# A change to a kernel

A Trainium2 kernel in Tile. Each change is traced through the code before it is run; then its result is given, and at the end why.

## The inputs

From the reference program:

~~~python
D_MODEL = 1024
BATCH = 1
SEQ = 256
DEPTH = 1
CTX_LEN = 256
GRID_W = 64
EPS = 1e-6
ML_WIDTH = D_MODEL // 2
ML_HEADS = 4
ML_HEAD_DIM = ML_WIDTH // ML_HEADS
ML_CHUNK = 128
GLA_WIDTH = D_MODEL - ML_WIDTH
GLA_HEADS = 4
GLA_DV = GLA_WIDTH // GLA_HEADS
GLA_KEY_WIDTH = GLA_WIDTH // 2
GLA_DK = GLA_KEY_WIDTH // GLA_HEADS
GLA_RANK = 16
GLA_TAU = 16.0
GLA_CHUNK = 64
CONV_W = 3
MIX_WIDTH = ML_WIDTH + GLA_WIDTH
PROJ_WIDTHS = (ML_WIDTH, ML_WIDTH, ML_WIDTH, ML_WIDTH, 4 * ML_HEADS,
               GLA_KEY_WIDTH, GLA_KEY_WIDTH, GLA_WIDTH, GLA_WIDTH, 2 * GLA_RANK)
P_TOTAL = sum(PROJ_WIDTHS)
PEER_HEADS = 8
PEER_NKEYS = 128
PEER_EXPERTS = PEER_NKEYS * PEER_NKEYS
PEER_TOPK = 16
PEER_QDIM = 256
PEER_BLOCK = 128
DEPTH_2 = 2
HEAD_DIM = 64
ROPE_THETA = 10000.0
ATTN_SCALE = HEAD_DIM ** -0.5
Q_BLOCK = 128
ATT_WIDTH = D_MODEL // 2
ATT_HEADS = ATT_WIDTH // HEAD_DIM
ATT_KV_HEADS = ATT_HEADS // 4
ATT_GROUP = ATT_HEADS // ATT_KV_HEADS
NA_WIDTH = D_MODEL // 4
def setup_inputs(seed=0):
    out = dict(first_inputs(seed))
    for name, value in second_inputs(seed + 1).items():
        if name != "x":
            out[name + "_2"] = value
    return out
def setup_inputs(seed=0):
    import zlib
    import numpy as np
    out = dict(_drawn_inputs(seed))
    spreads = {}
    factors = {'norm1_g': 7.104,
     'ml_norm_g': 28.588,
     'gla_alpha_b': 6.839,
     'gla_norm_g': 8.0,
     'norm2_g': 6.04,
     'norm_f_g': 2.727,
     'ctx_2': 3.488,
     'norm_gain_2': 8.0,
     'b_mod_2': 4.913,
     'att_q_gain_2': 8.0,
     'att_k_gain_2': 8.0,
     'pool_scale_2': 8.0,
     'na_q_gain_2': 8.0,
     'na_k_gain_2': 8.0,
     'na_rpb_2': 26.56}
    for name, (base, spread) in spreads.items():
        noise = np.random.default_rng([zlib.crc32(name.encode()), seed]).standard_normal(out[name].shape)
        drawn = base * np.exp(spread * noise) if base else spread * noise
        out[name] = jnp.asarray(drawn.astype(out[name].dtype))
    for name, factor in factors.items():
        out[name] = (out[name] * factor).astype(out[name].dtype)
    return out
~~~

## The kernel

This version passes the check below. Parts that the changes do not touch are left out, as marked.

~~~python
from contextlib import ExitStack
import numpy as np
import concourse.bass as bass
import concourse.tile as tile
from concourse import mybir
F32 = mybir.dt.float32
F32R = mybir.dt.float32r
I32 = mybir.dt.int32
U32 = mybir.dt.uint32
AF = mybir.ActivationFunctionType
ALU = mybir.AluOpType
AX = mybir.AxisListType
PSUM = bass.MemoryType.PSUM
EPS = 1e-6
P = 128
T = 256
D = 1024
# ... lines 18 to 31 left out
class Builder:
    def __init__(self, tc, A, out, dbg=None, stop=None):
        self.tc, self.nc, self.A, self.out = tc, tc.nc, A, out
# ... lines 35 to 38 left out
    def load(self, pool, shape, name, src=None, eng=None, dtype=F32, **kw):
        t = pool.tile(shape, dtype, name=name, **kw)
        (eng or self.nc.scalar).dma_start(t, self.A[name] if src is None else src)
        return t
    def rsqrt(self, pool, v, n, scale, eps, tag, mul=None):
        nc = self.nc
        x = pool.tile([P, n], F32, name=f"rsx_{tag}", tag=f"rsx_{tag}")
        y = pool.tile([P, n], F32, name=f"rsy_{tag}", tag=f"rsy_{tag}")
        t = pool.tile([P, n], F32, name=f"rst_{tag}", tag=f"rst_{tag}")
        nc.vector.tensor_scalar(x, v, scale, eps, op0=ALU.mult, op1=ALU.add)
        nc.vector.tensor_scalar(y.bitcast(I32), x.bitcast(I32), 1, None, op0=ALU.logical_shift_right)
        nc.vector.tensor_scalar(y.bitcast(I32), y.bitcast(I32), -1.0, float(0x5F3759DF),
                                op0=ALU.mult, op1=ALU.add)
        nc.vector.tensor_scalar(x, x, -0.5, None, op0=ALU.mult)
        for _ in range(3):
            nc.vector.tensor_mul(t, y, y)
            nc.vector.tensor_mul(t, t, x)
            nc.vector.scalar_tensor_tensor(y, t, 1.5, y, op0=ALU.add, op1=ALU.mult)
        if mul is not None:
            nc.vector.tensor_scalar(y, y, mul, None, op0=ALU.mult)
        return y
    def piece(self, src, split=True, low=None):
        nc = self.nc
        raw = self.st.tile([P, 1024], F32, name="raw", tag="raw", bufs=4)
        nc.sync.dma_start(raw, src)
        if not split:
            return raw
        H = self.st.tile([P, 1024], F32R, name="wH", tag="wH", bufs=self.nsplit)
        L = self.st.tile([P, 1024], F32R, name="wL", tag="wL", bufs=self.nsplit)
        nc.scalar.copy(H, raw)
        (low or nc.vector).tensor_sub(L, raw, H.bitcast(F32))
        for g, n in self.side:
            for _ in range(n):
# ... lines 72 to 78 stand in the diff
        gens = [g for g, _ in self.side]
        self.side = []
        while gens:
            for g in list(gens):
                try:
                    next(g)
                except StopIteration:
                    gens.remove(g)
    def mm3(self, ps, a, b, start, stop):
        mm = self.nc.tensor.matmul
        mm(ps, a[0], b[1], start=start, stop=False)
        mm(ps, a[0], b[0], start=False, stop=False)
        mm(ps, a[1], b[0], start=False, stop=stop)
    def acc(self, shape=(P, 512), name="acc"):
        return self.pp.tile(list(shape), F32, name=name, tag="acc", bufs=4)
    def ps(self, shape=(P, 512), name="ps"):
        return self.pp.tile(list(shape), F32, name=name, tag="ps", bufs=4)
    def proj_tok(self, src, h, cols, n=512):
        kk = 1024 // n
        out = [self.acc((P, n)) for _ in cols]
        np_ = 8 // kk
        for j in range(np_):
            H, L = self.piece(src[j])
            for o, c in zip(out, cols):
                for k in range(kk):
                    kg = j * kk + k
                    self.mm3(o, (h[0][:, kg, c:c + P], h[1][:, kg, c:c + P]),
                             (H[:, k * n:(k + 1) * n], L[:, k * n:(k + 1) * n]),
                             kg == 0, kg == 7)
        return out
    def proj_T(self, src, h, spans, n=512):
        kk = 1024 // n
        out = [self.acc((P, c1 - c0)) for c0, c1 in spans]
        for j in range(8 // kk):
            H, L = self.piece(src[j])
            for b, (o, (c0, c1)) in enumerate(zip(out, spans)):
                for k in range(kk):
                    kg = j * kk + k
                    s = k * n + b * P
                    self.mm3(o, (H[:, s:s + P], L[:, s:s + P]),
                             (h[0][:, kg, c0:c1], h[1][:, kg, c0:c1]), kg == 0, kg == 7)
        return out
    def cond(self, name):
        nc = self.nc
# ... lines 123 to 130 stand in the diff
        b = self.mp.tile([1, 512], F32, name="brow", tag="brow")
        nc.scalar.dma_start(b, brow)
        for j in range(4):
            raw = self.piece(src[j], split=False)
            for kk in range(2):
                k = 2 * j + kk
                g = 32 * (k % 4)
                nc.tensor.matmul(ps[g:g + 32], cond[:, k], raw[:, kk * 512:(kk + 1) * 512],
                                 start=k < 4, stop=k >= 4, tile_position=(0, g))
            if j == 0:
# ... lines 141 to 150 stand in the diff
    def mod_cols(self, dst, m, c):
        nc = self.nc
        ps = self.ps((P, 4, 2), name="mcps")
        for b in range(4):
            nc.tensor.matmul(ps[:, b, :], m[:, b * P:(b + 1) * P], self.sel2, start=True, stop=True)
        nc.vector.tensor_copy(dst[:, 4 * c:4 * c + 4, :], ps)
    def mod_row(self, dst, m, i):
        ps = self.ps(name="mrps")
        self.nc.tensor.matmul(ps, self.sel2[:, i:i + 1].to_broadcast([P, P]), m, start=True, stop=True)
        self.nc.scalar.copy(dst, ps)
    def rms_unit(self, pool, x, tag):
        nc = self.nc
        ss = pool.tile([P, 2], F32, name="nss", tag="nss", bufs=2)
        xn = pool.tile([P, 2, D], F32, name="nxn", tag="nxn", bufs=1)
        nc.scalar.activation(xn[:, 0], x[:, 0], AF.Square, accum_out=ss[:, 0:1])
        nc.vector.scalar_tensor_tensor(xn[:, 1], x[:, 1], 1.0, x[:, 1], op0=ALU.mult, op1=ALU.mult,
                                       accum_out=ss[:, 1:2])
        r = self.rsqrt(pool, ss, 2, 1.0 / D, EPS, "n")
        nc.vector.tensor_scalar(xn[:, 0], x[:, 0], r[:, 0:1], None, op0=ALU.mult)
        nc.scalar.activation(xn[:, 1], x[:, 1], AF.Copy, scale=r[:, 1:2])
        return xn
    def flips(self, xn):
        for kp in range(4):
            ps = self.ps((P, 2, T), name="nps")
            for tb in range(2):
                for kk in range(2):
                    k = 2 * kp + kk
                    self.nc.tensor.transpose(ps[:, kk, tb * P:(tb + 1) * P], xn[:, tb, k * P:(k + 1) * P],
                                             self.ident)
            yield kp, ps
    def affine(self, pool, src, k, A, B, h, c0):
        nc = self.nc
        d0, d1 = h[0][:, k, c0:c0 + T], h[1][:, k, c0:c0 + T]
        hf = pool.tile([P, T], F32, name="nhf", tag="nhf", bufs=4)
        nc.scalar.activation(d0, src, AF.Identity, scale=A(k), bias=B(k))
        nc.vector.tensor_scalar(hf, src, A(k), B(k), op0=ALU.mult, op1=ALU.add)
        (nc.gpsimd if k % 2 else nc.vector).tensor_sub(d1, hf, d0.bitcast(F32))
    def norm_T(self, pool, x, A, B, h, c0, tag):
        for kp, ps in self.flips(self.rms_unit(pool, x, tag)):
            for kk in range(2):
                self.affine(pool, ps[:, kk], 2 * kp + kk, A, B, h, c0)
    def build(self):
        with ExitStack() as es:
# ... lines 194 to 199 left out
            self.g2 = b1.enter_context(self.tc.tile_pool(name="b1", bufs=1, side="right")).tile(
                [P, D], F32, name="g2row")
            with self.stream(2) as self.st:
                self.mixers()
            if self.stop == "mix":
                return b1.close()
            with self.stream(3) as self.st:
                self.peer()
                b1.close()
# ... lines 209 to 211 left out
    def consts(self):
        cp, nc = self.cp, self.nc
        self.ident = self.load(cp, [P, P], "ident")
        self.sel2 = self.load(cp, [P, 2], "sel2")
        self.ones2 = self.load(cp, [1, 32], "ones2")
        self.cd, self.cd2 = self.cond("cond"), self.cond("cond2")
# ... lines 218 to 241 stand in the diff
        for c in range(2):
            cols = [c0 + tb * P for _, c0, _, _ in parts for tb in range(2)]
            out = self.proj_tok(src[c], h, cols)
            i = 0
            for x, c0, g, _ in parts:
                for tb in range(2):
                    t = pool.tile([P, 512], F32, name="aot", tag="aot", bufs=2)
                    nc.vector.tensor_mul(t, out[i], g[:, c * 512:(c + 1) * 512])
# ... lines 250 to 276 stand in the diff
                                               op0=ALU.add, op1=ALU.mult)
                for k in range(4 * c, 4 * c + 4):
# ... lines 279 to 323 stand in the diff
        def conv(dst, ps, b, lat, ctx):
            w = lambda j: cw[:, b, j:j + 1]
            y = mx.tile([P, 512], F32, name="cvy", tag="cvy", bufs=2)
            n = T + (T if ctx else 0)
            nc.scalar.activation(y[:, :n], ps[:, :n], AF.Copy, scale=w(1))
            segs = [(0, T, 64)] + ([(T, 512, T)] if ctx else [])
            for s, e, l in segs:
                yv = y[:, s:e].rearrange("p (r l) -> p r l", l=l)
                pv = ps[:, s:e].rearrange("p (r l) -> p r l", l=l)
                nc.vector.scalar_tensor_tensor(yv[:, :, 1:], pv[:, :, :l - 1], w(0), yv[:, :, 1:],
# ... lines 334 to 340 stand in the diff
        o = self.proj_T(A["w_mq"], h, [L] * 4)
        for b in range(4):
            conv(self.qT[:, b], o[b], b, True, False)
        self.v1 = mx.tile([P, 4, 4, P + 1], F32, name="v1")
        nc.gpsimd.memset(self.v1[:, :, :, P:], 1.0)
        o = self.proj_tok(A["w_mv"], h, four)
# ... lines 347 to 378 stand in the diff
        ab = self.load(gp, [P, 2, 2], "alpha_b")
        gg = self.load(gp, [P, 512], "gla_g", src=A["gla_g"].to_broadcast([P, 512]))
        gm = self.load(gp, [P, 2, P], "gla_mask")
        reset = gp.tile([P, 513], F32, name="reset")
        nc.gpsimd.memset(reset, 1.0)
        nc.gpsimd.memset(reset[:, 0::64], 0.0)
        AT = [gp.tile([P, 2, 2, P], F32, name=f"gAT{hh}") for hh in range(2)]
# ... lines 386 to 401 stand in the diff
                                             initial=0.0, op0=ALU.mult, op1=ALU.add)
                yield
                c64 = lambda a, n: a.to_broadcast([P, n, 64])
                dq = gp.tile([P, T], F32, name="dq", tag="dq", bufs=2)
                nc.vector.tensor_sub(f3(dq), b3[:, 0:4], c64(b3[:, 0:4, rp:rp + 1], 4))
                de = gp.tile([P, 512], F32, name="de", tag="de", bufs=2)
                nc.vector.tensor_sub(f3(de), c64(b3[:, :, ep:ep + 1], 8), b3)
                ex = gp.tile([P, 3, T], F32, name="gex", tag="gex", bufs=2)
                nc.scalar.activation(ex[:, 0], dq, AF.Exp, scale=1.0 / 16)
                nc.scalar.activation(ex[:, 1], dq, AF.Exp, scale=-1.0 / 16)
                nc.scalar.activation(ex[:, 2], b[:, 0:T], AF.Exp, scale=1.0 / 16)
                nc.scalar.activation(de, de, AF.Exp, scale=1.0 / 16)
                Dk = gp.tile([P, 8], F32, name="gD", tag="gD", bufs=2)
                nc.scalar.activation(Dk[:, :, None], b3[:, :, ep:ep + 1], AF.Exp, scale=1.0 / 16)
                yield
                q, k = self.gqT[:, blk], self.gkT[:, blk]
                qt[d, blk] = gp.tile([P, T], F32, name=f"qt{d}{blk}")
                kt[d, blk] = gp.tile([P, T], F32, name=f"kt{d}{blk}")
                qs[d, blk] = gp.tile([P, T], F32, name=f"qs{d}{blk}")
                nc.vector.scalar_tensor_tensor(qt[d, blk], q, 0.125, ex[:, 0], op0=ALU.mult, op1=ALU.mult)
                nc.vector.tensor_mul(kt[d, blk], k[:, 0:T], ex[:, 1])
# ... lines 423 to 428 stand in the diff
                ks = gp.tile([P, 4, P], F32, name="ks", tag="ks", bufs=2)
                nc.scalar.copy(ks, tp)
                S = gp.tile([P, 4, P], F32, name=f"SS{d}{blk}")
                SS[d, blk] = S
                order = [4, 5, 6, 7, 0, 1, 2, 3] if d == 0 else [7, 6, 5, 4, 3, 2, 1, 0]
                prev = None
                for i, c in enumerate(order[:7]):
                    r0 = 64 * (c % 2)
                    sp = self.ps((P, P), name="stps")
                    for hh in range(2):
                        hd = 2 * blk + hh
                        nc.tensor.matmul(sp[64 * hh:64 * hh + 64], ks[r0:r0 + 64, c // 2, 64 * hh:64 * hh + 64],
                                         self.gv[r0:r0 + 64, c // 2, hd * P:(hd + 1) * P],
                                         start=True, stop=True, tile_position=(r0, 64 * hh))
                    nxt = order[i + 1]
                    cur = S[:, nxt] if i >= 3 else gp.tile([P, P], F32, name="Srun", tag=f"Srun{d}{blk}", bufs=2)
                    if prev is None:
                        nc.vector.tensor_copy(cur, sp)
                    else:
                        nc.vector.scalar_tensor_tensor(cur, prev, Dk[:, c:c + 1], sp, op0=ALU.mult, op1=ALU.add)
# ... lines 449 to 459 stand in the diff
                for d in range(2):
                    for blk in range(2):
                        nc.tensor.matmul(ap[:, d, blk], kt[d, blk][r0:r0 + 64, t0:t0 + P],
                                         qt[d, blk][r0:r0 + 64, t0:t0 + P], start=True, stop=True)
                for d in range(2):
                    nc.vector.copy_predicated(AT[hh][:, d],
                                              gm[:, d:d + 1, :].bitcast(U32).to_broadcast([P, 2, P]), ap[:, d])
                op = self.acc((P, 2, P), name="glo")
                for blk in range(2):
                    hd = 2 * blk + hh
                    for d in range(2):
                        nc.tensor.matmul(op[:, blk], AT[hh][:, d, blk], self.gv[:, tb, hd * P:(hd + 1) * P],
                                         start=(d == 0), stop=False, skip_group_check=True)
                    for d in range(2):
                        for c in (2 * tb, 2 * tb + 1):
                            o0 = 64 * (c % 2)
                            nc.tensor.matmul(op[o0:o0 + 64, blk], qs[d, blk][r0:r0 + 64, c * 64:(c + 1) * 64],
                                             SS[d, blk][r0:r0 + 64, c], start=False, stop=(d == 1),
# ... lines 478 to 491 stand in the diff
            nc.scalar.copy(ig[32 * d:32 * d + 4], self.xg[64 + 32 * d:68 + 32 * d])
        b = lp.tile([64, 512], F32, name="mlb")
        r = ls
        one = lp.tile([64, 1], F32, name="mlone")
        nc.gpsimd.memset(one, 1.0)
        um = lp.tile([P, 512], F32, name="um")
        def scan(dst, src, op):
            lo, hi = slice(0, 32), slice(32, 64)
            o2, o5 = (lambda q, n: one[q].to_broadcast([32, n])), 512
            nc.vector.tensor_tensor_scan(dst[lo, T:], o2(lo, T), src[lo, T:], initial=0.0,
                                         op0=ALU.mult, op1=op)
            nc.vector.tensor_tensor_scan(dst[lo, :T], o2(lo, T), src[lo, :T], initial=dst[lo, 511:512],
                                         op0=ALU.mult, op1=op)
            nc.vector.tensor_tensor_scan(dst[hi, ::-1], o2(hi, o5), src[hi, ::-1], initial=0.0,
                                         op0=ALU.mult, op1=op)
        scan(b, ls, ALU.add)
# ... lines 508 to 511 left out
        tp = self.ps((P, 4, P), name="umtp")
        for tb in range(4):
# ... lines 514 to 518 left out
        hml = lp.tile([P, 2, 4, P], F32, name="hml")
        yield
        for h in range(4):
            sT = []
            for half in range(2):
                s = self.ps((P, 2, T), name="mlsps")
                for i in range(2):
                    sb = 2 * half + i
                    nc.tensor.matmul(s[:, i], self.kT[:, h, sb * P:(sb + 1) * P], self.qT[:, h],
                                     start=True, stop=True)
                sT.append(s)
            rb = self.ps((P, 2, T), name="rbps")
            E = []
            for d in range(2):
                nc.tensor.matmul(rb[:, d], self.ident[0:64, 32 * d + h:32 * d + h + 1].to_broadcast([64, P]),
                                 r[:, 0:T], start=True, stop=True)
                e = lp.tile([P, 4, T], F32, name="mlE", tag="mlE", bufs=2)
                for sb in range(4):
                    t0, t1 = {(0, 1): (0, P), (1, 0): (P, T)}.get((sb, d), (0, T))
                    u = umT[:, sb, 32 * d + h:32 * d + h + 1]
                    if sb >= 2:
                        nc.scalar.activation(e[:, sb], rb[:, d], AF.Exp, scale=-1.0, bias=u)
                        continue
                    dg = slice(sb * P, (sb + 1) * P)
                    nc.vector.tensor_scalar(e[:, sb, dg], rb[:, d, dg], u, 0.0, op0=ALU.subtract, op1=ALU.max)
                    nc.scalar.activation(e[:, sb, dg], e[:, sb, dg], AF.Exp, scale=-1.0)
                    nc.vector.tensor_mul(e[:, sb, dg], e[:, sb, dg], mask[:, d])
# ... lines 546 to 554 stand in the diff
            for tb in range(2):
                o = self.acc((P, 2, P + 1), name="mlo")
                for d in range(2):
                    sbs = [2, 3] + ([0] if d == 0 and tb == 0 else [1] if d == 1 and tb == 1 else [0, 1])
                    for i, sb in enumerate(sbs):
                        nc.tensor.matmul(o[:, d], E[d][:, sb, tb * P:(tb + 1) * P], self.v1[:, sb, h],
                                         start=(i == 0), stop=(i == len(sbs) - 1))
                dn = lp.tile([P, 2, 1], F32, name="mldn", tag="mldn", bufs=3)
                nc.scalar.activation(dn, o[:, :, P:], AF.Abs)
                nc.vector.tensor_tensor(dn[:, :, 0], dn[:, :, 0], en[:, tb, h::32], op=ALU.max)
                nc.vector.reciprocal(dn, dn)
# ... lines 566 to 573 stand in the diff
        t_ = lambda shape, name, dt=F32, bufs=1: pool.tile(shape, dt, name=name, tag=name, bufs=bufs)
        vals, idx = t_([P, 8, 2, 16], "tkv"), t_([P, 8, 2, 16], "tki", U32)
        for r in range(16):
            v, ix, s = vals[:, r // 2, r % 2], idx[:, r // 2, r % 2], S[:, r]
            V.max(v[:, 0:8], s)
            V.max_index(ix[:, 0:8], v[:, 0:8], s)
            V.match_replace(s, v[:, 0:8], s, -3.0e38)
            yield
            V.max(v[:, 8:16], s)
            V.max_index(ix[:, 8:16], v[:, 8:16], s)
            yield
# ... lines 585 to 587 left out
        yield
        cand, ec = t_([P, 8, NC], "tkc"), t_([P, 8, NC], "tke")
        for dst, src in ((cand, vals), (ec, xf)):
# ... lines 591 to 628 left out
        V.tensor_tensor(g, g, sm.to_broadcast([P, 8, 16]), op=ALU.mult)
        yield
        ps = self.ps((P, 3, P), name="tkps")
# ... lines 632 to 634 left out
    def peer(self):
        nc, tc, A = self.nc, self.tc, self.A
        with ExitStack() as es:
            pool = lambda name, s=es, **kw: s.enter_context(
                tc.tile_pool(name=name, bufs=1, reuse_waits="tile", **kw))
            pe = pool("peer")
            self.iota = self.load(pe, [P, P], "iota", src=A["iota"].to_broadcast([P, P]))
            sel = pe.tile([P, 3, T], F32, name="sel")
            ata = pool("ATa").tile([P, 64, T], F32, name="ATa")
            eh = ExitStack()
            hp = pool("h2", eh, side="right")
            h2 = [hp.tile([P, 8, T], F32R, name=f"h2T{i}") for i in range(2)]
            with tc.tile_pool(name="np2", bufs=1, reuse_waits="tile") as npool:
                self.norm_T(npool, self.x, lambda k: self.a2[:, k:k + 1], lambda k: self.m2[:, 0, k, 0:1],
                            h2, 0, "n2")
            def u_tile(i1, at):
                H, L = self.piece(A["u"][i1], low=nc.gpsimd if i1 < 64 and i1 % 2 else None)
# ... lines 652 to 656 left out
            with tc.tile_pool(name="tk", bufs=1, reuse_waits="tile") as tk:
                S = [tk.tile([P, 16, P], F32, name=f"S{tb}") for tb in range(2)]
                with tc.tile_pool(name="qk", bufs=1, reuse_waits="tile") as qk:
# ... lines 660 to 671 left out
                gens = [self.topk(tk, tb, S[tb], sel) for tb in range(2)]
# ... lines 673 to 677 left out
                for i1 in range(64):
                    u_tile(i1, ata[:, i1])
                    for _ in range(2):
                        next(it, None)
                for _ in it:
                    pass
# ... lines 684 to 686 left out
            eh.close()
            self.dbg("sel", sel)
            with tc.tile_pool(name="oh", bufs=1, reuse_waits="tile", side="right") as op:
                self.mp = op
                neg = op.tile([P, 2, T], F32, name="nsel")
                nc.vector.tensor_scalar(neg, sel[:, 0::2], -1.0, None, op0=ALU.mult)
                def mods():
                    for l in range(2):
                        for c in range(4):
                            yield from self.mod2(l, c)
                mods = mods()
# ... lines 698 to 718 stand in the diff
                                                op=ALU.mult)
            out = [self.acc(name="vacc") for _ in range(4)]
            with tc.tile_pool(name="vw", bufs=1, reuse_waits="tile", side="right") as vp:
                for i1 in range(128):
                    w = (ata if i1 < 64 else atb)[:, i1 % 64]
                    WH = vp.tile([P, T], F32R, name="WH", tag="WH", bufs=3)
                    WL = vp.tile([P, T], F32R, name="WL", tag="WL", bufs=3)
                    nc.scalar.copy(WH, w)
                    nc.gpsimd.tensor_sub(WL, w, WH.bitcast(F32))
                    H, L = self.piece(A["v"][i1])
                    for tb in range(2):
                        for dh in range(2):
                            c = slice(tb * P, (tb + 1) * P)
                            d = slice(dh * 512, (dh + 1) * 512)
                            self.mm3(out[2 * tb + dh], (WH[:, c], WL[:, c]), (H[:, d], L[:, d]),
                                     i1 == 0, i1 == 127)
                for tb in range(2):
                    for dh in range(2):
                        d = slice(dh * 512, (dh + 1) * 512)
                        t = vp.tile([P, 512], F32, name="vtmp", tag="vtmp", bufs=2)
                        nc.vector.tensor_mul(t, out[2 * tb + dh], self.g2[:, d])
# ... lines 740 to 744 left out
    def block2(self):
        nc, tc, A = self.nc, self.tc, self.A
        with ExitStack() as es:
            bp = es.enter_context(tc.tile_pool(name="b2", bufs=1))
            self.mp = bp
            with tc.tile_pool(name="nf", bufs=1) as nf:
                row = self.load(nf, [P, D], "normf", src=A["normf"].to_broadcast([P, D]))
                ss = nf.tile([P, 2], F32, name="fss")
                sq = nf.tile([P, 2, D], F32, name="fsq")
# ... lines 754 to 765 left out
    def layer(self, l, bp, ng, rope):
        nc, tc, A = self.nc, self.tc, self.A
# ... lines 768 to 771 left out
        four, tbs = [0, P, 2 * P, 3 * P], list(range(nb))
# ... lines 773 to 775 left out
        with tc.tile_pool(name="lq", bufs=1) as lq:
            new = lambda name, shape, dt=F32: lq.tile(shape, dt, name=name)
            qs = new("qs", [P, 8, nt], F32R)
            kk = [new(f"k{i}", [P, 2, 512], F32R) for i in range(2)]
# ... lines 780 to 783 left out
            with tc.tile_pool(name="lh", bufs=1, side="right") as lh:
                h = [lh.tile([P, 8, 512], F32R, name=f"b2h{i}") for i in range(2)]
                with tc.tile_pool(name="ln", bufs=1, side="right") as ln:
# ... lines 787 to 789 left out
                with tc.tile_pool(name="lt", bufs=1, side="right") as lt:
                    self.project(l, lt, h, rope, nb, nt, qs, kk, nqs, nk, av, nv, bz, ag, bn)
            gates = []
            with tc.tile_pool(name="lm", bufs=1, side="right") as lm:
                self.mp = lm
                gp = bp
                for i in range(1 if last else 2):
                    gates.append(gp.tile([P, D], F32, name=f"gate{i}", tag=f"gate{i}"))
# ... lines 798 to 805 left out
            with tc.tile_pool(name="la", bufs=1, side="right") as la:
                self.attend(l, la, nt, qs, kk, nqs, nk, av, nv, bz, ag, bn, cat)
            self.dbg(f"cat{l}", cat)
        with tc.tile_pool(name="lc", bufs=1) as lc:
# ... lines 810 to 822 left out
    def project(self, l, lt, h, rope, nb, nt, qs, kk, nqs, nk, av, nv, bz, ag, bn):
        nc, A = self.nc, self.A
        W = A["w_in_2"][l]
        four, cols = [0, P, 2 * P, 3 * P], [i * P for i in range(nb)]
        gr = self.load(lt, [P, 6, 64], "gains", src=A["gains"][l:l + 1].to_broadcast([P, 6, 64]))
# ... lines 828 to 831 left out
        def rms(parts, raws):
            n = sum(p[2] for p in parts)
            ss = lt.tile([P, 32], F32, name="hss2", tag="hss2", bufs=2)
            o = 0
            for i, c0, nh, _ in parts:
                sq = lt.tile([P, 512], F32, name="hsq2", tag="hsq2", bufs=2)[:, :nh * 64]
# ... lines 838 to 858 left out
        def gain(v, nh, i):
# ... lines 860 to 916 left out
        for c, dst in ((3, ag), (4, bn)):
            for b, o in enumerate(self.proj_T(W[c], h, [(0, nt)] * 4)):
                nc.scalar.activation(dst[:, b], o, AF.Silu)
    def attend(self, l, la, nt, qs, kk, nqs, nk, av, nv, bz, ag, bn, cat):
        nc, A = self.nc, self.A
        bias = self.load(la, [P, 2, 4, T], "na_bias", src=A["na_bias"][l])
# ... lines 923 to 943 left out
        def softmax_T(q, kH, kL, n, bi, dst):
# ... lines 945 to 955 left out
            tp = self.ps((P, n // P, P), name="tps")
# ... lines 957 to 1001 left out
def _pieces(w, n=512):
    m, kk = w.shape[1] // n, 1024 // n
# ... lines 1004 to 1017 left out
    o2 = np.zeros((1, 32), f)
# ... lines 1019 to 1021 left out
    two = lambda a, b: np.ascontiguousarray(np.stack([a.reshape(D), b.reshape(D)], -1).reshape(8, P, 2).transpose(1, 0, 2))
# ... lines 1023 to 1027 left out
    wm, gb, lw = np.zeros((D, P), f), np.zeros((P, 1), f), np.zeros((P, 2, T), f)
# ... lines 1029 to 1082 left out
    row, cl = t // 64, t % 64
# ... lines 1084 to 1100 left out
def kernel(**inputs):
# ... lines 1102 to 1105 left out
    arrays, A = {}, {}
    for name, a in arrs.items():
        a = np.ascontiguousarray(a)
        arrays[f"in_{name}_dram"] = a
        A[name] = nc.dram_tensor(f"in_{name}_dram", a.shape, mybir.dt.from_np(a.dtype), kind="ExternalInput").ap()
# ... lines 1111 to 1115 left out
~~~

## The check

Each version is built for the chip and then run in the instruction-level simulator with its race detector on. The run must end, and the outputs must be finite and agree with the reference within bounds. A version can fail by a data race, a semaphore race, a deadlock, NaN or inf, wrong values, a read of memory that it has not written, or a refusal by the build. The simulator fills memory that was never written with NaN and refuses most reads of bytes that still belong to an earlier tile. Tile gives a tile its slot at its first write; tiles of one tag take their slots in the order in which the code first writes them, while other ready work may be reordered; a deadlock over slots is found when the kernel is built.

## Change 1, to the kernel above

~~~diff
--- before.py
+++ after.py
@@ -72,7 +72,7 @@
                 next(g, None)
         return H, L
     def stream(self, nsplit):
-        self.nsplit, self.side = nsplit, []
+        self.nsplit, self.side, self.nmod = nsplit, [], 1
         p = self.tc.tile_pool(name="stream", bufs=1, reuse_waits="tile")
         return p
     def finish(self):
@@ -123,8 +123,12 @@
         raw = self.load(self.cp, [P, 8, 2], name)
         c = self.cp.tile([P, 8, 32], F32, name=name + "P")
         nc.gpsimd.memset(c, 0.0)
-        nc.scalar.activation(c[:, :, 0:2], raw, AF.Silu)
+        self.silu2(c[:, :, 0:2], raw, raw)
+        nc.vector.tensor_scalar(c[:, :, 0:2], c[:, :, 0:2], 0.5, None, op0=ALU.mult)
         return c
+    def silu2(self, dst, src, x):
+        self.nc.scalar.activation(dst, src, AF.Tanh, scale=0.5)
+        self.nc.vector.scalar_tensor_tensor(dst, dst, 1.0, x, op0=ALU.add, op1=ALU.mult)
     def mod_gen(self, cond, src, brow, got):
         nc = self.nc
         ps = self.ps(name="modps")
@@ -141,10 +145,10 @@
                 nc.tensor.matmul(ps[0:32], self.ones2, b, start=False, stop=False, tile_position=(0, 0))
             if j < 3:
                 yield
-        m = self.mp.tile([P, 512], F32, name="modP", tag="modP", bufs=2)
+        m = self.mp.tile([P, 512], F32, name="modP", tag="modP", bufs=self.nmod)
         nc.vector.tensor_copy(m, ps)
+        yield
         got(m)
-        yield
     def mod_chunk(self, cond, src, brow, got):
         for _ in self.mod_gen(cond, src, brow, got):
             pass
@@ -218,24 +222,47 @@
         self.mcols = [cp.tile([P, 2, 8, 2], F32, name=f"mc{l}") for l in range(2)]
     def mixers(self):
         nc, tc, A = self.nc, self.tc, self.A
-        with tc.tile_pool(name="mixtop", bufs=1) as mt, tc.tile_pool(name="mx", bufs=1) as mx:
-            self.g1 = mt.tile([P, D], F32, name="g1row")
-            self.mp, self.mx = mt, mx
-            self.mix_core(mx)
-            with tc.tile_pool(name="mixT", bufs=1, side="right") as tp:
-                mixT = [tp.tile([P, 8, T], F32R, name=f"mixT{i}") for i in range(2)]
-                for kp in (2, 3, 0, 1):
-                    ps = self.ps((P, 2, T), name="mtps")
-                    src = (self.mo, self.gr)[kp // 2]
-                    for kk in range(2):
-                        for tb in range(2):
-                            k = (2 * kp + kk) % 4
-                            nc.tensor.transpose(ps[:, kk, tb * P:(tb + 1) * P],
-                                                src[:, tb, k * P:(k + 1) * P], self.ident)
-                    nc.scalar.copy(mixT[0][:, 2 * kp:2 * kp + 2], ps)
-                    nc.vector.tensor_sub(mixT[1][:, 2 * kp:2 * kp + 2], ps,
-                                         mixT[0][:, 2 * kp:2 * kp + 2].bitcast(F32))
-                self.add_out(tp, A["w_out"], mixT, [(self.x, 0, self.g1, 0)])
+        es = ExitStack()
+        pool = lambda name, s=es, **kw: s.enter_context(tc.tile_pool(name=name, bufs=1, reuse_waits="tile", **kw))
+        with es:
+            self.mp = pool("mixtop")
+            self.nmod = 2
+            mx = self.mx = pool("mx")
+            er = ExitStack()
+            hp = pool("hp", er, side="right")
+            h = [hp.tile([P, 8, 512], F32R, name=f"hT{i}") for i in range(2)]
+            self.front(h)
+            self.g1 = self.gr = self.mo = self.gv = self.gkT = None
+            eg = ExitStack()
+            gla = self.gla(pool("gla", eg))
+            self.side = [(self.later(), 1), (gla, 2)]
+            self.xg = None
+            self.w_in(mx, h, True)
+            for _ in gla:
+                pass
+            eg.close()
+            mo = pool("mlo")
+            self.g1 = mo.tile([P, D], F32, name="g1row")
+            em = ExitStack()
+            self.side = [self.side[0], (self.mlstm(pool("ml", em)), 2)]
+            self.w_in(mx, h, False)
+            self.finish()
+            em.close()
+            er.close()
+            tp = pool("mixT", side="right")
+            mixT = [tp.tile([P, 8, T], F32R, name=f"mixT{i}") for i in range(2)]
+            for kp in (2, 3, 0, 1):
+                ps = self.ps((P, 2, T), name="mtps")
+                src = (self.mo, self.gr)[kp // 2]
+                for kk in range(2):
+                    for tb in range(2):
+                        k = (2 * kp + kk) % 4
+                        nc.tensor.transpose(ps[:, kk, tb * P:(tb + 1) * P],
+                                            src[:, tb, k * P:(k + 1) * P], self.ident)
+                nc.scalar.copy(mixT[0][:, 2 * kp:2 * kp + 2], ps)
+                nc.vector.tensor_sub(mixT[1][:, 2 * kp:2 * kp + 2], ps,
+                                     mixT[0][:, 2 * kp:2 * kp + 2].bitcast(F32))
+            self.add_out(tp, A["w_out"], mixT, [(self.x, 0, self.g1, 0)])
             self.dbg("x1", self.x)
     def add_out(self, pool, src, h, parts):
         nc = self.nc
@@ -250,27 +277,22 @@
                     xs = x[:, tb, c * 512:(c + 1) * 512]
                     nc.vector.tensor_add(xs, xs, t)
                     i += 1
-    def mix_core(self, mx):
+    def mod(self, c, got):
+        return self.mod_gen(self.cd, self.A["w_mod"][c], self.A["b_mod"][c], got)
+    def front(self, h):
         nc, tc, A = self.nc, self.tc, self.A
-        er = ExitStack()
-        hp = er.enter_context(tc.tile_pool(name="hp", bufs=1, side="right"))
-        h = [hp.tile([P, 8, 512], F32R, name=f"hT{i}") for i in range(2)]
         m1, m2 = (self.cp.tile([P, 2, 8, 2], F32, name=f"m{i}") for i in (1, 2))
         a1 = self.cp.tile([P, 8, 2], F32, name="a1")
         self.a2, self.m2 = self.cp.tile([P, 8], F32, name="a2"), m2
-        mod = lambda c, got: self.mod_gen(self.cd, A["w_mod"][c], A["b_mod"][c], got)
         with tc.tile_pool(name="np", bufs=1, side="right") as npool:
-            ctx = self.load(npool, [P, 2, D], "ctx", eng=nc.sync)
+            ctx = self.load(npool, [P, 2, D], "ctx")
             self.consts()
             xT = npool.tile([P, 2, 8, T], F32, name="xT")
-            for i, src in enumerate((self.x, ctx)):
-                for kp, ps in self.flips(self.rms_unit(npool, src, "n1")):
+            n1g = self.load(self.cp, [P, 8], "norm1_g")
+            def unit(i):
+                for kp, ps in self.flips(self.rms_unit(npool, (self.x, ctx)[i], "n1")):
                     (nc.scalar.copy if kp % 2 else nc.vector.tensor_copy)(xT[:, i, 2 * kp:2 * kp + 2], ps)
-            n1g = self.load(self.cp, [P, 8], "norm1_g")
-            for c in range(2):
-                for v in range(2):
-                    for _ in mod(2 * v + c, lambda m: self.mod_cols(m1[:, v], m, c)):
-                        pass
+            def affine(c):
                 k = slice(4 * c, 4 * c + 4)
                 nc.vector.scalar_tensor_tensor(a1[:, k], m1[:, 1, k], 1.0,
                                                n1g[:, k, None].to_broadcast([P, 4, 2]),
@@ -279,45 +301,70 @@
                     for i in range(2):
                         self.affine(npool, xT[:, i, k], k, lambda k: a1[:, k, i:i + 1],
                                     lambda k: m1[:, 0, k, i:i + 1], h, i * T)
+            gens = [self.mod(2 * v + c, lambda m, v=v, c=c: self.mod_cols(m1[:, v], m, c))
+                    for c in range(2) for v in range(2)]
+            def go(g, n):
+                for _ in range(n):
+                    next(g, None)
+            go(gens[0], 3)
+            unit(0)
+            go(gens[0], 1)
+            go(gens[1], 2)
+            go(gens[0], 1)
+            unit(1)
+            go(gens[1], 2)
+            go(gens[2], 2)
+            go(gens[1], 1)
+            affine(0)
+            go(gens[2], 2)
+            go(gens[3], 2)
+            go(gens[2], 1)
+            go(gens[3], 3)
+            affine(1)
         self.dbg("h", h[0].bitcast(F32))
-        def later():
-            row = lambda dst, c: lambda m: self.mod_row(dst[:, c * 512:(c + 1) * 512], m, 0)
+    def later(self):
+        nc = self.nc
+        row = lambda dst, c: lambda m: self.mod_row(dst[:, c * 512:(c + 1) * 512], m, 0)
+        for v in range(2):
             for c in range(2):
-                yield from mod(4 + c, row(self.g1, c))
-            for v in range(2):
-                for c in range(2):
-                    yield from mod(6 + 2 * v + c, lambda m: self.mod_cols(m2[:, v], m, c))
-            n2g = self.load(self.cp, [P, 8], "norm2_g")
-            nc.vector.scalar_tensor_tensor(self.a2, m2[:, 1, :, 0], 1.0, n2g, op0=ALU.add, op1=ALU.mult)
-            for c in range(2):
-                yield from mod(10 + c, row(self.g2, c))
-        with tc.tile_pool(name="gla", bufs=1) as gp:
-            self.gr = None
-            self.side = [(later(), 1)]
-            self.w_in(mx, h, self.gla(gp))
-            er.close()
-            with tc.tile_pool(name="ml", bufs=1, side="right") as lp:
-                self.side.append((self.mlstm(lp), 1))
-                self.finish()
-    def w_in(self, mx, h, gla):
+                yield from self.mod(6 + 2 * v + c, lambda m: self.mod_cols(self.m2[:, v], m, c))
+        n2g = self.load(self.cp, [P, 8], "norm2_g")
+        nc.vector.scalar_tensor_tensor(self.a2, self.m2[:, 1, :, 0], 1.0, n2g, op0=ALU.add, op1=ALU.mult)
+        for c in range(2):
+            yield from self.mod(10 + c, row(self.g2, c))
+        while self.g1 is None:
+            yield
+        for c in range(2):
+            yield from self.mod(4 + c, row(self.g1, c))
+    def w_in(self, mx, h, first):
         nc, A = self.nc, self.A
         L, LC = (0, T), (0, 512)
+        four, two = [0, P, 2 * P, 3 * P], [0, P]
+        if not first:
+            o = self.proj_tok(A["w_gr"], h, two)
+            self.gr = mx.tile([P, 2, 512], F32, name="gr")
+            for i in range(2):
+                self.silu2(self.gr[:, i], o[i], o[i])
+                nc.vector.tensor_mul(self.gr[:, i], self.gr[:, i], self.glh[:, i])
+            o = self.proj_tok(A["w_mo"], h, two)
+            self.mo = mx.tile([P, 2, 512], F32, name="mo")
+            for i in range(2):
+                nc.scalar.activation(self.mo[:, i], o[i], AF.Tanh, scale=0.5)
+            return
         misc, = self.proj_T(A["w_misc"], h, [LC], n=P)
         gb = self.load(mx, [P, 1], "gate_b")
         self.xg = mx.tile([P, 512], F32, name="xg")
         nc.vector.tensor_scalar(self.xg, misc, gb, None, op0=ALU.add)
+        o = self.proj_T(A["w_gk"], h, [LC, LC, L, L])
         self.gkT = mx.tile([P, 2, 512], F32, name="gkT")
         self.gqT = mx.tile([P, 2, T], F32, name="gqT")
-        o = self.proj_T(A["w_gk"], h, [LC, LC, L, L])
         for b in range(2):
             nc.scalar.copy(self.gkT[:, b], o[b])
             nc.vector.tensor_copy(self.gqT[:, b], o[2 + b])
-        four, two = [0, P, 2 * P, 3 * P], [0, P]
+        o = self.proj_tok(A["w_gv"], h, four)
         self.gv = mx.tile([P, 4, 512], F32, name="gv")
-        o = self.proj_tok(A["w_gv"], h, four)
         for i in range(4):
             (nc.scalar.copy if i % 2 else nc.vector.tensor_copy)(self.gv[:, i], o[i])
-        self.side.append((gla, 2))
         cw = self.load(mx, [P, 8, 3], "conv_w")
         self.kT = mx.tile([P, 4, 512], F32, name="kT")
         self.qT = mx.tile([P, 4, T], F32, name="qT")
@@ -334,7 +381,7 @@
                                                op0=ALU.mult, op1=ALU.add)
                 nc.vector.scalar_tensor_tensor(yv[:, :, :l - 1], pv[:, :, 1:], w(2), yv[:, :, :l - 1],
                                                op0=ALU.mult, op1=ALU.add)
-            nc.scalar.activation(dst, y[:, :n], AF.Silu)
+            self.silu2(dst, y[:, :n], y[:, :n])
         o = self.proj_T(A["w_mk"], h, [LC] * 4)
         for b in range(4):
             conv(self.kT[:, b], o[b], 4 + b, True, True)
@@ -347,32 +394,16 @@
         for i in range(4):
             (nc.scalar.copy if i % 2 else nc.vector.tensor_copy)(
                 self.v1[:, i, :, :P], o[i].rearrange("p (h d) -> p h d", h=4))
-        o = self.proj_tok(A["w_gr"], h, two)
-        self.gr = mx.tile([P, 2, 512], F32, name="gr")
-        for i in range(2):
-            nc.scalar.activation(self.gr[:, i], o[i], AF.Silu)
-        self.mo = mx.tile([P, 2, 512], F32, name="mo")
-        o = self.proj_tok(A["w_mo"], h, two)
-        for i in range(2):
-            nc.scalar.activation(self.mo[:, i], o[i], AF.Sigmoid)
-    def log_sigmoid(self, pool, dst, x, n):
+    def head_norm(self, pool, src, gain, tag, mul, sq=("hsq", 1)):
         nc = self.nc
-        t = pool.tile([n, 512], F32, name="lst", tag="lst", bufs=2)
-        nc.scalar.activation(t, x, AF.Abs)
-        nc.scalar.activation(t, t, AF.Exp, scale=-1.0)
-        nc.scalar.activation(t, t, AF.Ln, bias=1.0)
-        nc.vector.scalar_tensor_tensor(dst, x, 0.0, t, op0=ALU.min, op1=ALU.subtract)
-    def head_norm(self, pool, src, gain, gate, tag):
-        nc = self.nc
-        sq = pool.tile([P, 4, P], F32, name="hsq", tag="hsq", bufs=1)
+        sq = pool.tile([P, 4, P], F32, name="hsq", tag=sq[0], bufs=sq[1])
         nc.scalar.activation(sq, src, AF.Square)
         ss = pool.tile([P, 4], F32, name="hss", tag="hss", bufs=2)
         nc.vector.reduce_sum(ss, sq, axis=AX.X)
-        r = self.rsqrt(pool, ss, 4, 1.0 / P, EPS, tag)
-        nc.vector.tensor_tensor(sq, src, r[:, :, None].to_broadcast([P, 4, P]), op=ALU.mult)
-        f = sq.rearrange("p h d -> p (h d)")
-        nc.gpsimd.tensor_tensor(gate, gate, gain, op=ALU.mult)
-        nc.vector.tensor_mul(gate, f, gate)
+        r = self.rsqrt(pool, ss, 4, 1.0 / P, EPS, tag, mul=mul)
+        nc.vector.tensor_tensor(src, src, r[:, :, None].to_broadcast([P, 4, P]), op=ALU.mult)
+        f = src.rearrange("p h d -> p (h d)")
+        nc.gpsimd.tensor_tensor(f, f, gain, op=ALU.mult)
     def gla(self, gp):
         nc, A = self.nc, self.A
         lrw = self.load(gp, [P, 2, T], "lr_w2")
@@ -386,16 +417,36 @@
         for hh in range(2):
             nc.gpsimd.memset(AT[hh], 0.0)
         qt, kt, qs, SS = {}, {}, {}, {}
+        todo = []
+        while self.xg is None:
+            yield
+        for d in range(2):
+            for blk in range(2):
+                ps = self.ps(name="alps")
+                nc.tensor.matmul(ps, lrw[:, d, blk * P:(blk + 1) * P], self.xg, start=True, stop=True)
+                xa = gp.tile([P, 512], F32, name="xa", tag="xa", bufs=4)
+                t = gp.tile([P, 512], F32, name="lst", tag="lst", bufs=4)
+                nc.vector.tensor_scalar(xa, ps, ab[:, d, blk:blk + 1], None, op0=ALU.add)
+                todo.append((xa, xa, t))
+                yield
+        self.mls = self.mx.tile([64, 512], F32, name="mls")
+        todo.append((self.mls, self.xg[0:64], self.mls))
+        for _, x, t in todo:
+            nc.scalar.activation(t, x, AF.Abs)
+            nc.scalar.activation(t, t, AF.Exp, scale=-1.0)
+        yield
+        for _, x, t in todo:
+            nc.scalar.activation(t, t, AF.Ln, bias=1.0)
+        for dst, x, t in todo:
+            nc.vector.scalar_tensor_tensor(dst, x, 0.0, t, op0=ALU.min, op1=ALU.subtract)
+        yield
+        while self.gkT is None:
+            yield
         for d in range(2):
             rev = (lambda a: a) if d == 0 else (lambda a: a[:, ::-1])
             rp, ep = (32, 63) if d == 0 else (31, 0)
             for blk in range(2):
-                ps = self.ps(name="alps")
-                nc.tensor.matmul(ps, lrw[:, d, blk * P:(blk + 1) * P], self.xg, start=True, stop=True)
-                xa = gp.tile([P, 512], F32, name="xa", tag="xa", bufs=2)
-                nc.vector.tensor_scalar(xa, ps, ab[:, d, blk:blk + 1], None, op0=ALU.add)
-                self.log_sigmoid(gp, xa, xa, P)
-                b = gp.tile([P, 512], F32, name="gb", tag="gb", bufs=2)
+                xa, _, b = todo[2 * d + blk]
                 f3 = lambda a: a.rearrange("p (c l) -> p c l", l=64)
                 b3 = f3(b)
                 nc.vector.tensor_tensor_scan(rev(b), rev(reset[:, d:d + 512]), rev(xa),
@@ -423,6 +474,8 @@
                 nc.vector.scalar_tensor_tensor(qs[d, blk], q, 0.125, ex[:, 2], op0=ALU.mult, op1=ALU.mult)
                 nc.vector.tensor_mul(de, k, de)
                 yield
+                while self.gv is None:
+                    yield
                 tp = self.ps((P, 4, P), name="kstp")
                 for tb in range(4):
                     nc.tensor.transpose(tp[:, tb], de[:, tb * P:(tb + 1) * P], self.ident)
@@ -449,11 +502,10 @@
                     prev = cur
                     if i % 3 == 2:
                         yield
-        while self.gr is None:
-            yield
+        self.glh = self.mx.tile([P, 2, 512], F32, name="glh")
         for tb in range(2):
             t0 = tb * P
-            o = gp.tile([P, 2, 2, P], F32, name="go", tag="go", bufs=1)
+            o = self.glh[:, tb].rearrange("p (b h d) -> p b h d", b=2, h=2)
             for hh in range(2):
                 r0 = 64 * hh
                 ap = self.ps((P, 2, 2, P), name="attps")
@@ -478,14 +530,13 @@
                                              skip_group_check=True, tile_position=(r0, o0))
                 nc.scalar.copy(o[:, :, hh], op)
                 yield
-            self.head_norm(gp, o.rearrange("p b h d -> p (b h) d"), gg, self.gr[:, tb], "gl")
+            self.head_norm(gp, o.rearrange("p b h d -> p (b h) d"), gg, "gl", 0.5, ("xa", 4))
             yield
     def mlstm(self, lp):
         nc, A = self.nc, self.A
         mg = self.load(lp, [P, 512], "ml_g", src=A["ml_g"].to_broadcast([P, 512]))
         mask = self.load(lp, [P, 2, P], "ml_mask")
-        ls = lp.tile([64, 512], F32, name="mlls")
-        self.log_sigmoid(lp, ls, self.xg[0:64], 64)
+        ls = self.mls
         ig = lp.tile([64, 512], F32, name="mlig")
         nc.gpsimd.memset(ig, 0.0)
         for d in range(2):
@@ -546,9 +597,9 @@
                     if t1 - t0 == T:
                         og = slice((1 - sb) * P, (2 - sb) * P)
                         nc.scalar.activation(e[:, sb, og], rb[:, d, og], AF.Exp, scale=-1.0, bias=u)
-                    nc.vector.scalar_tensor_tensor(e[:, sb, t0:t1], sT[0][:, sb, t0:t1], float(P) ** -0.5,
+                    nc.vector.scalar_tensor_tensor(e[:, sb, t0:t1], sT[0][:, sb, t0:t1], 0.25 * float(P) ** -0.5,
                                                    e[:, sb, t0:t1], op0=ALU.mult, op1=ALU.mult)
-                nc.vector.scalar_tensor_tensor(e[:, 2:], sT[1], float(P) ** -0.5, e[:, 2:],
+                nc.vector.scalar_tensor_tensor(e[:, 2:], sT[1], 0.25 * float(P) ** -0.5, e[:, 2:],
                                                op0=ALU.mult, op1=ALU.mult)
                 E.append(e)
                 yield
@@ -566,8 +617,13 @@
                 hd = hml[:, tb, h]
                 nc.vector.tensor_scalar(hd, o[:, 0, :P], dn[:, 0], None, op0=ALU.mult)
                 nc.vector.scalar_tensor_tensor(hd, o[:, 1, :P], dn[:, 1], hd, op0=ALU.mult, op1=ALU.add)
+        while self.mo is None:
+            yield
         for tb in range(2):
-            self.head_norm(lp, hml[:, tb], mg, self.mo[:, tb], "ml")
+            self.head_norm(lp, hml[:, tb], mg, "ml", 0.5)
+            f = hml[:, tb].rearrange("p h d -> p (h d)")
+            nc.vector.scalar_tensor_tensor(self.mo[:, tb], self.mo[:, tb], 1.0, f, op0=ALU.add, op1=ALU.mult)
+            yield
     def topk(self, pool, tb, S, sel):
         nc = self.nc
         V, X = nc.vector, AX.X
@@ -698,21 +754,21 @@
                 for tg in range(64):
                     if tg % 2:
                         next(mods, None)
-                    o1 = op.tile([P, 4, P], F32, name="oh1", tag="oh1", bufs=2)
-                    o2 = op.tile([P, 4, P], F32, name="oh2", tag="oh2", bufs=2)
                     ps = self.ps((P, 4, P), name="Gps")
                     for i in range(4):
                         t = 4 * tg + i
+                        o1 = op.tile([P, P], F32, name="oh1", tag="oh1", bufs=8)
+                        o2 = op.tile([P, P], F32, name="oh2", tag="oh2", bufs=8)
                         (nc.gpsimd if i > 1 else nc.vector).tensor_scalar(
-                            o2[:, i], self.iota, sel[:, 1, t:t + 1], None, op0=ALU.is_equal)
+                            o2, self.iota, sel[:, 1, t:t + 1], None, op0=ALU.is_equal)
                         if i % 2:
-                            nc.scalar.activation(o1[:, i], self.iota, AF.Abs, bias=neg[:, 0, t:t + 1])
-                            nc.scalar.activation(o1[:, i], o1[:, i], AF.Relu, bias=sel[:, 2, t:t + 1],
+                            nc.scalar.activation(o1, self.iota, AF.Abs, bias=neg[:, 0, t:t + 1])
+                            nc.scalar.activation(o1, o1, AF.Relu, bias=sel[:, 2, t:t + 1],
                                                  scale=neg[:, 1, t:t + 1])
                         else:
-                            nc.vector.tensor_scalar(o1[:, i], self.iota, sel[:, 0, t:t + 1], sel[:, 2, t:t + 1],
+                            nc.vector.tensor_scalar(o1, self.iota, sel[:, 0, t:t + 1], sel[:, 2, t:t + 1],
                                                     op0=ALU.is_equal, op1=ALU.mult)
-                        nc.tensor.matmul(ps[:, i], o2[:, i], o1[:, i], start=True, stop=True)
+                        nc.tensor.matmul(ps[:, i], o2, o1, start=True, stop=True)
                     for j, at in enumerate((ata, atb)):
                         v = at[:, :, 4 * tg:4 * tg + 4]
                         nc.vector.tensor_tensor(v, v, ps[:, :, 64 * j:64 * j + 64].rearrange("p t i -> p i t"),
~~~

### Trace

1. Hunks in order.
   - `stream` adds `self.nmod = 1`.
   - `cond` and new `silu2` replace Silu with Tanh plus a vector op.
   - `mod_gen`: `modP` has `bufs=self.nmod`, and the last `yield` moves from after `got(m)` to before it.
   - `mixers` is rebuilt: pools mixtop, mx, hp, gla, mlo, ml, mixT. `g1` moves to mlo.
   - `front` steps four `mod_gen` generators by hand with `go`.
   - `later` is reordered and waits for `g1`.
   - `w_in` splits in two, with proj calls before tile creation.
   - `head_norm` works in place.
   - `gla` batches the log-sigmoids (tags xa, lst, 4 each), adds `mls` and `glh`, and waits on xg, gkT, gv.
   - `mlstm` uses `mls`, a 0.25 factor, and waits on mo.
   - `peer` one-hots become `[P, P]` tiles, 8 per tag.

2. Does `silu2` keep the algebra? Tanh(x/2)+1 times x is 2·silu(x). `cond` multiplies by 0.5. `kT` and `qT` are each doubled, so the scores are fourfold, and `0.25 * float(P) ** -0.5` appears in both score lines. `gr` is doubled and meets `glh` scaled by `mul` 0.5; `mo` becomes (tanh+1) times a value scaled by 0.5. For `gr`, the vector op has one PSUM input, `o[i]`, and one SBUF input, `dst`; the Trainium skill's PSUM page allows one PSUM tensor input on VectorE. The algebra closes.

3. `front` trips. A generator yields at j=0, 1, 2, then after the copy; the fifth `next` runs `got`. gens[0] gets 3+1+1=5; gens[1] 2+2+1=5; then `affine(0)`, which needs c=0 for both v. gens[2] gets 2+2+1=5 and gens[3] 2+3=5, then `affine(1)`. Every `got` runs before its reader. At most two `modP` tiles live, and `nmod` is 2 there. The lambdas bind `v=v, c=c`. Here the author counted five steps per generator.

4. Flags. `self.xg`, `gkT`, `gv`, `gr`, `mo` are each created after the `proj_*` call and written before the next `piece`, so a side generator never sees a name whose bytes are unwritten. `gqT` is written in the same loop as `gkT`. `mls` is written in `gla`, which `for _ in gla: pass` drains before `mlstm` exists. `later` waits on `g1`, and `finish` drains it before `add_out`.

5. `gla` buffers: `xa, _, b = todo[2 * d + blk]` makes the lst tile the scan output, after `xa` took min(x,0) minus lst. Four live tiles of each tag, four slots. `head_norm` takes tag xa a fifth time, after the scans have read the first. `glh` is written and normed in `gla`, then read in the second `w_in`. These hold.

6. Can `glo` jam the acc tag? The split pieces number 1+4+4+4+4+4=21, two steps each. The misc piece and w_gk use ten steps, w_gv eight (three useful), w_mk and w_mq sixteen; so `glo` starts in piece 0 of w_mv, before the four outs are first written. The second `glo` comes in piece 1 with all four acc slots taken. It must wait for an out to be evacuated; the remaining w_mv matmuls depend on no `glo`, and ready work may go ahead of it. The tag order (glo, four outs, glo) is consistent, so no cycle. `AT[1]` for tb=1 waits with one ps slot, `modps` holds another, leaving two.

7. Space during gla, in bytes per partition: stream 32768, hp 32768, b1 4096, mixtop 6144, mx 55488, gla about 68896; sum 200160. The printed cp tiles add about 3520 and x (if `[P, 2, 1024]`) 8192, giving 211872, against about 208 KiB. It is tight, and the lines that allocate x are left out. The old layout summed 2048 less (`mls` plus half of `glh` plus the extra xa and lst slots, against `g1`, gb, go and hsq gone). It fits on what is printed.

8. The moved `yield` in its other users. `mod_chunk` exhausts its generator, and `later` is drained by `finish`. The one user left steps by count, in `peer`:
   `for l in range(2): for c in range(4): yield from self.mod2(l, c)`, driven by `if tg % 2: next(mods, None)` for tg in 0..63.
   That is 32 calls. The body of `mod2` is left out; it takes l and c and presumably returns one `mod_gen`.

9. Count by hand. One `mod_gen` has three yields under `if j < 3` plus one at the end: four. Eight generators give 32 yields.
   - Before: call 4 runs j=3, copy, `got(m)`, then yields; call 32 runs the eighth `got`.
   - After: call 4 stops at the yield after the copy; call 5 (tg=9) runs `got` of chunk 0 and goes on to j=0 of chunk 1.
   - Middle: call 17 runs `got` of (0,3).
   - Last: call 29 (tg=57) runs `got` of (1,2) and starts (1,3); calls 30 and 31 do j=1 and j=2; call 32 (tg=63) does j=3, the copy to `modP`, and stops. `got` of (1,3) needs call 33.

10. Does anything drain `mods` afterwards? The hunk prints lines 698 to 718, then follow `op=ALU.mult)` and `out = [self.acc(name="vacc") ...]`, dedented to the `with` of pool oh. `mods` is local and no printed line steps it again. Lines 740 to 744 are left out, but they lie past the close of oh, which holds `modP`. So the last `got` does not run.

11. What stays unwritten? `mcols` has a `[P, 2, 8, 2]` tile per layer: two values times two column halves, four chunks, matching c in 0..3. The (1,3) chunk should be four k columns of one value in `mcols[1]`. Its other parts are written, so the tile has a slot and the build can proceed. Layer 1's modulation would read those columns; that line is left out, but the tile's only evident purpose is this. The bytes are in the lasting cp pool and never written, so the simulator's NaN fill comes through and spreads into layer 1's normed input.

12. The `peer` one-hots: eight 512-byte slots equal the old two of 2048; each i writes o2 and o1 before its matmul. `nmod` is 1 there and the chunks run one after another, so `modP` with one slot is safe.

13. Weighing: the space total is only near the limit and the acc wait clears. The missing 33rd step is certain on every schedule. Forecast: the build succeeds, and NaN from the unwritten last quarter of `mcols[1]` appears in layer 1. It is at root an unwritten read, but the fill should make it show as NaN on the way.

Verdict before the run: it produces NaN or inf (chance of passing: 7 in 100).

### Result

The version read memory that it had not written, or went out of bounds.

~~~text
RuntimeError: Attempt to read data for sbuf tensor mc1_114 (id: 23) accessed memory that's partially uninitialized
~~~

## Trying a fix

Steps 9 to 11 found this fault. The message names `mc1_114`, the `mcols` tile of layer 1, as partially uninitialized: the (1,3) chunk's `got` needs a 33rd `next(mods, None)`. A repair can finish `mods` while pool `oh` is open.

~~~diff
--- before.py
+++ after.py
@@ -774,4 +774,6 @@
                         nc.vector.tensor_tensor(v, v, ps[:, :, 64 * j:64 * j + 64].rearrange("p t i -> p i t"),
                                                 op=ALU.mult)
+                for _ in mods:
+                    pass
             out = [self.acc(name="vacc") for _ in range(4)]
             with tc.tile_pool(name="vw", bufs=1, reuse_waits="tile", side="right") as vp:
~~~

The loop runs `got` of (1,3) before `oh` closes, so its matmuls read `modP` while it is live and the last columns of `mc1` are written. It takes one ps slot after the last `Gps` and no extra memory. The remaining risk is a second fault behind the first: the SBUF total of 211872 against about 208 KiB, or wrong values later. The build already finished with that layout, which makes the space risk small. Chance of passing: 88 in 100.

The patched version passed the check.

The run confirms that the leftover `got` was the fault and that no second one shows in the check; on a chip the patched version was not run. Draining `mods` cures the fault and keeps the moved `yield` and the rest of the change. A single further `next(mods, None)` at the same place should serve as well, on the count of 32 yields. That count and the (1,3) chunk rest on the left-out `mod2`.

## Why change 1 failed

The rule that refuses this read of unwritten bytes is the check's; the count of calls and yields is the code's. Before the change `got(m)` stood ahead of the last `yield`, so the last of the 32 calls still ran it, and `mods` needed no drain. A chip would be harmed too: the code never computes those modulation columns, so the values would be stale (not run).

The trace in hindsight. Steps 8 to 10 decided it, and the recount agrees with them.

Step 13 is false in "NaN from the unwritten last quarter of `mcols[1]` appears in layer 1": the simulator refused the read itself, so no NaN was reported. Step 11 made the same claim in "the simulator's NaN fill comes through".

Step 7 is false in "half of `glh`": the whole 4096 bytes count. The new terms are then 14336 against 12288 removed, which gives its 2048; with half, the difference would be 0.

Steps 8 and 11 rested on the unseen `mod2` and the unseen reader; the message and the pass of the patched version bear them out. That pass also settles, for the build and the simulator, the doubts over space and the acc slots.

To carry over. When a `yield` in a generator moves across the work it guards, recount every caller that advances it a fixed number of times, and check that the last piece of work still runs or that the generator is drained afterwards.
